# A change to a kernel

A Trainium2 kernel in raw Bass. Each change is traced through the code before it is run; then its result is given, and at the end why.

## The inputs

From the reference program:

~~~python
D_MODEL = 1024
BATCH = 1
SEQ = 512
DEPTH = 4
N_MIXERS = 3
EPS = 1e-6
CHUNK = 128
A_WIDTH = 2 * D_MODEL
A_GROUPS = 8
A_GROUP_DIM = A_WIDTH // A_GROUPS
HEAD_DIM = 128
B_HEADS = D_MODEL // HEAD_DIM
B_PATTERNS = ((128, 1), (512, 4), (2048, 16))
N_B_GROUPS = len(B_PATTERNS)
B_WIDTH = B_HEADS * HEAD_DIM
B_IN_WIDTH = 3 * N_B_GROUPS * B_WIDTH + B_WIDTH
ROPE_DIM = HEAD_DIM // 4
ROPE_THETA = 500000.0
POOL_SIZES = (2, 4, 8, 16)
N_POOL = len(POOL_SIZES)
C_WIDTH = 2 * D_MODEL
C_GROUP = C_WIDTH // N_POOL
N_A = (DEPTH + 2) // 3
N_B = (DEPTH + 1) // 3
N_C = DEPTH // 3
DEPTH_2 = 2
GRID_W = 64
CTX_LEN = 256
N_LAYERS_A = (DEPTH_2 + 2) // N_MIXERS
N_LAYERS_B = (DEPTH_2 + 1) // N_MIXERS
N_LAYERS_C = DEPTH_2 // N_MIXERS
N_MOD = 6
HEAD_DIM_2 = 64
N_HEADS = D_MODEL // (2 * HEAD_DIM_2)
V_HEAD_DIM = 2 * HEAD_DIM_2
Q_BLOCK = 128
ROPE_THETA_2 = 10000.0
D_FF = 4 * D_MODEL
HYENA_EMB_DIM = 33
HYENA_FILTER_ORDER = 64
HYENA_SHORT_WIDTH = 3
CONV_WIDTH = 31
def setup_inputs(seed=0):
    out = dict(first_inputs(seed))
    for name, value in second_inputs(seed + 1).items():
        if name != "x":
            out[name + "_2"] = value
    return out
def setup_inputs(seed=0):
    import zlib
    import numpy as np
    out = dict(_drawn_inputs(seed))
    spreads = {}
    factors = {'b_q_gain': 7.577,
     'b_k_gain': 6.677,
     'norm_mix_pre_2': 3.272,
     'norm_mix_post_2': 4.014,
     'norm_mlp_pre_2': 3.641,
     'norm_mlp_post_2': 4.183,
     'attn_lambda_2': 8.0,
     'attn_subln_2': 7.015,
     'hy_b_in_2': 5.621,
     'hy_b_short_2': 6.767,
     'hy_filt_freq_2': 5.085,
     'hy_b_out_2': 8.0}
    for name, (base, spread) in spreads.items():
        noise = np.random.default_rng([zlib.crc32(name.encode()), seed]).standard_normal(out[name].shape)
        drawn = base * np.exp(spread * noise) if base else spread * noise
        out[name] = jnp.asarray(drawn.astype(out[name].dtype))
    for name, factor in factors.items():
        out[name] = (out[name] * factor).astype(out[name].dtype)
    return out
~~~

## The kernel

This version passes the check below. Parts that the changes do not touch are left out, as marked.

~~~python
from contextlib import ExitStack
import numpy as np
import concourse.bass as bass
from concourse import mybir
F32 = mybir.dt.float32
F32R = mybir.dt.float32r
BF16 = mybir.dt.bfloat16
ALU = mybir.AluOpType
ACT = mybir.ActivationFunctionType
AX = mybir.AxisListType
P = 128
S = 512
D = 1024
KD = D // P
TT = S // P
# ... lines 16 to 18 left out
AW = 2 * D
# ... lines 20 to 30 left out
PACKS = [
    [("norm_gain", 4 * KD), ("a_v_gain", 2 * AW // P), ("c_scale", AW // P), ("b_q_gain", 3), ("b_k_gain", 3),
# ... lines 33 to 50 left out
class Signal:
    def __init__(self, sem, step, counted):
        self.sem, self.step, self.counted = sem, step, counted
        self.n, self.at = 0, {}
    def did(self, *event):
        self.n += self.step
        self.at[event] = self.n
        return self.sem, self.step
    def also(self, *event):
        self.at[event] = self.n
    def of(self, *event):
        return self.sem, (self.counted[event] if self.counted is not None else 1)
# ... lines 63 to 65 left out
    def then_inc(self, *a):
        return self
    def wait_ge(self, *a):
        return self
    def sem_inc(self, *a):
        return self
    def matmul(self, *a, **k):
        return self
# ... lines 74 to 90 left out
POST_ORDER = [1, 0, 3, 2, 5, 4, 7, 6]
BESIDE = [(fi, w) for fi in range(2) for w in range(2)]
def panels_of(I):
    src, at = [], {}
    def add(w, k0, n0, *name):
        at[name] = len(src)
        src.append(w.rearrange("(k p) n -> p k n", p=P)[:, k0:k0 + KD, n0:n0 + 256])
# ... lines 98 to 104 stand in the diff
                add(win, 0, q * 256, L, "u", q)
            for n in range(4):
                add(wout, half * KD, n * 256, L, "o", half, n)
    def mlp(L, l):
        for iq in range(4):
            for n in range(4):
                add(I["w_mlp_in_2"][l], 0, iq * D + n * 256, L, "i", iq, n)
# ... lines 112 to 123 left out
    for g in range(4):
        for n in range(2):
            add(I["c_w_in"][0], 0, g * 512 + n * 256, "C", "x", g, n)
        for n in range(2):
            add(I["c_w_in"][0], 0, AW + g * 512 + n * 256, "C", "z", g, n)
        at["C", "w", g] = len(src)
        src.append(I["c_w_grp"][0][g].rearrange("(k p) n -> p k n", p=P))
# ... lines 131 to 135 left out
        for part, name in enumerate("qkv"):
# ... lines 137 to 140 left out
    for m, part in H_PARTS:
# ... lines 142 to 145 left out
    return src, at
def setting(nc, ctx, I):
    E = Env()
# ... lines 149 to 153 left out
    E.x = sb("x", [P, KD, S])
    E.Yh, E.Yl = phase(("Yh", [P, KD, S], F32R), ("Yl", [P, KD, S], F32R))
    _, E.hdX = phase(("overYl7", [P, 2 * KD - 1, S], F32), ("hdX", [64, S], F32))
    E.fY, = phase(("fY", [P, 2 * KD, S], F32))
    E.wtH, _, E.pwH = phase(("wtH", [P, TT, 512], F32), ("overY1", [P, TT, S], F32), ("pwH", [P, 4, S], F32))
    sb("overY", [P, 2 * KD, S])
    E.Wr, = phase(("Wr", [P, SLOTS, 2048], F32))
    E.Wl = sb("Wl", [P, SLOTS, 2048], F32R)
    E.Wh = sb("Wh", [P, SLOTS, 2048], F32R)
    E.ones, E.ident = sb("ones", [P, P]), sb("ident", [P, P])
    E.PK = sb("PK", [P, NCOL])
    E.mod = sb("mod", [P, 112])
    E.GC = sb("GC", [P, 2, 5, KD])
    E.sc2 = sb("sc2", [P, KD, 2])
    E.eps = sb("eps", [P, 2])
    E.acc = sb("acc", [P, S])
    E.rc = sb("rc", [P, 2, TT])
    E.rs = sb("rs", [P, 2, S])
    E.sq = sb("sq", [P, 2, S])
    E.tmp = sb("tmp", [P, 4, S])
    E.ps = [ctx.enter_context(nc.psum_tensor(f"ps{b}", [P, S], F32)) for b in range(4)]
    E.psx = ctx.enter_context(nc.psum_tensor("psx", [P, 4, S], F32))
    E.psf = E.psx[:].rearrange("p b n -> p (b n)")
    E.tmpf = E.tmp[:].rearrange("p b n -> p (b n)")
    E.kspec = nc.dram_tensor("kspec", (2, TT, P, D), F32).ap()
    sb("line", [P, 16])
    with ExitStack() as over:
        E.Ah, E.Al = sb("Ah", [P, KD, S], F32R, over), sb("Al", [P, KD, S], F32R, over)
        E.stage, E.rows = phase(("stage", [P, TT, D], F32), ("rows", [P, 4, P], F32))
        E.vA, E.wsT, E.bA, E.szA, E.modw, E.macc, E.ssA, E.vst = phase(
            ("vA", [P, TT, AW], F32), ("wsT", [P, 8, P], F32), ("bA", [P, 8, P], F32), ("szA", [P, 2, S], F32),
            ("modw", [P, 2, 2, 512], F32), ("macc", [P, 512], F32), ("ssA", [P, 16], F32), ("vst", [P, 2, S], F32))
        E.QB, E.KB, E.VB, E.maskB, E.PB, E.ropeB, E.stB, E.PTB, E.szB = phase(
            ("QB", [P, 3, 2, S], F32), ("KB", [P, 3, 2, S], F32), ("VB", [P, 3, TT, 256], F32),
            ("maskB", [P, 4, 512], BF16), ("PB", [P, 2, 512], F32), ("ropeB", [32, 2, S], F32),
            ("stB", [P, B_UNITS, 4], F32), ("PTB", [P, 4, 512], F32), ("szB", [P, S], F32))
        E.xcC, E.s0C, E.s1C, E.Ch, E.Cl, E.szC, E.cntC = phase(
            ("xcC", [P, 2, S + 16], F32), ("s0C", [P, S + 16], F32), ("s1C", [P, S + 16], F32),
            ("Ch", [P, 4, S], F32R), ("Cl", [P, 4, S], F32R), ("szC", [P, 4, S], F32), ("cntC", [P, 4, S], F32))
        (E.QD1, E.KD1, E.VD1, E.QD0, E.KD0, E.VD0, E.Uh, E.Ul, E.PD, E.ropeD, E.stD, E.colF) = phase(
            ("QD1", [P, 2, S], F32), ("KD1", [P, 2, NK], F32), ("VD1", [P, TT + CT, 256], F32),
            ("QD0", [P, 2, S], F32), ("KD0", [P, 2, NK], F32), ("VD0", [P, TT + CT, 256], F32),
            ("Uh", [P, KD, CTX], F32R), ("Ul", [P, KD, CTX], F32R), ("PD", [P, 2, NK], F32),
            ("ropeD", [P, 2, S], F32), ("stD", [P, 24], F32), ("colF", [P, 16], F32))
        E.cst, E.xctx, E.csq, E.zF, E.kF, E.aF, E.hdF, E.w1F, E.w2F = phase(
            ("cst", [P, CT, D], F32), ("xctx", [P, KD, CTX], F32), ("csq", [P, 4, CTX], F32), ("zF", [33, S], F32),
            ("kF", [64, S], F32), ("aF", [64, S], F32), ("hdF", [64, 2, S], F32), ("w1F", [33, 64], F32), ("w2F", [64, 2, 64], F32))
        _, E.hsF, E.tabF = phase(("overD1", [P, 8, S], F32), ("hsF", [P, 2, 2, TT, 512], F32), ("tabF", [P, 2, TT, 256], F32))
        E.yt, = phase(("yt", [P, KD, S], F32))
        E.x0H, E.wH, _, E.uH = phase(("x0H", [P, KD, S], F32), ("wH", [P, KD, S], F32), ("over1", [P, 2, TT, 512], F32),
                                     ("uH", [P, 2, S + 2], F32))
    E.dlF, E.woF, E.decF, E.kcF = phase(("dlF", [P, D], F32), ("woF", [64, 2 * D], F32), ("decF", [P, 2, S], F32), ("kcF", [P, 2, 2, 512], F32))
    E.leave, = phase(("leave", [P, TT, D], F32))
    E.kS11, _, E.tabI, _, E.tabH, E.kS10, _, E.soH = phase(
        ("kS11", [P, 2, 2, 512], F32), ("overAh", [P, TT, S], F32), ("tabI", [P, 2, 2, 512], F32), ("over0", [P, TT + 2 * KD, S], F32),
        ("tabH", [P, 2, TT, 256], F32), ("kS10", [P, 2, 2, 512], F32), ("overu", [P, TT, 512], F32), ("soH", [P, 512], F32))
    _, E.sumH = phase(("over00", [P, 4 * KD + TT, S], F32), ("sumH", [P, 4, S], F32))
    E.kS0 = E.fY[:].rearrange("p (w h f) n -> p w h f n", w=2, h=2)[:, :, 1, :, :]
    E.p1D = E.rs[:].rearrange("p a n -> p (a n)")[:, 0:NK]
    E.rowA, E.sumA = E.rs[:, 1, 0:63], E.rs[:, 1, P:2 * P]
    E.wsr = E.vst[:].rearrange("p a n -> p (a n)").rearrange("p (g n) -> p g n", g=8)
    E.PT, E.gateB = (E.tmp, E.PTB), (E.sq[:, 0, :], E.szB[:])
    E.QD, E.KD, E.VD = (E.QD0, E.QD1), (E.KD0, E.KD1), (E.VD0, E.VD1)
    E.lamD = E.PD[:, 0, 0:256].rearrange("p (a n) -> p a n", a=4)
# ... lines 218 to 225 stand in the diff
def spectrum(E, n):
    t = (2, 10, 5, 13)[n]
    return E.fY[:, t:t + 3, :]
def back_bank(half, n):
    return n if half else (5, 7, 4, 6)[n]
def filtered(E, half, fi):
    return (E.kS10, E.kS11)[fi] if half else E.kS0[:, :, fi::2, :]
def pk(E, name, i):
    return E.PK[:, COL[name] + i:COL[name] + i + 1]
def shift(E, l, c, k, ctx=False):
# ... lines 236 to 238 left out
    E.signals = {n: Signal(s, step, counted and counted[n]) for n, (s, step) in sems.items()}
    E.T, E.X, E.HI, E.LO, E.A, E.V, E.G = (E.signals[n] for n in ("tile", "aux", "hi", "lo", "act", "dve", "pool"))
    E.RAW = [E.signals[f"raw{s}"] for s in range(SLOTS)]
    E.MODW = [E.signals["modw0"], E.signals["modw1"]]
    E.STK = [E.signals[f"stk{n}"] for n in range(4)]
# ... lines 244 to 247 left out
def sp_program(E, sp):
    LDX, T = E.signals["ld_x"], E.T
    for b in range(TT):
        sp.dma_start(E.stage[:, b, :], E.I["x"][0, b * P:(b + 1) * P, :]).then_inc(*LDX.did(b))
    for p, src in enumerate(E.panels):
# ... lines 253 to 255 left out
        sp.dma_start(E.Wr[:, s, :].rearrange("p (k n) -> p k n", k=src.shape[1]), src).then_inc(*E.RAW[s].did(p))
# ... lines 257 to 261 left out
def pool_program(E, pool):
    A, V, G, HI, LO, X = E.A, E.V, E.G, E.HI, E.LO, E.X
    x, tmp = E.x, E.tmp
    def split(p):
        s = p % SLOTS
        pool.wait_ge(*HI.of(p))
        for c in range(0, 2048, 512):
            part = slice(c, c + 512)
            last = pool.tensor_tensor(E.Wl[:, s, part], E.Wr[:, s, part], E.Wh[:, s, part].bitcast(F32), ALU.subtract)
        last.then_inc(*LO.did(p))
    def ahead(*name):
        p = E.at[name] + 2
        if p < len(E.panels):
            split(p)
    def norm(L, hi, lo, cols=S):
        for k in range(1, KD, 2):
            pool.wait_ge(*A.of("nh", L, k))
            pool.tensor_tensor(lo[:, k, :], tmp[:, k % 4, 0:cols], hi[:, k, :].bitcast(F32), ALU.subtract).then_inc(*G.did("h", L, k))
    def out(L, half):
        for n in range(4):
            ahead(L, "o", half, n)
    def mixer_a(L):
        norm(L, E.Ah, E.Al)
# ... lines 285 to 287 left out
        for n in range(8):
            ahead(L, "v", n)
        for half in range(2):
            for q in range(4 * half, 4 * half + 4):
                ahead(L, "z", q)
                ahead(L, "u", q)
            out(L, half)
    def mixer_b():
        norm("B", E.Ah, E.Al)
        for i in range(4):
            t = 0
            for g in range(3):
                for qk in range(2):
                    for f in range(2):
                        if t:
                            rope(i, t - 1)
                        if f == 0:
                            ahead("B", "qk", i, g, qk)
                        t += 1
            for g in range(3):
                ahead("B", "v", i, g)
                if g == 0:
                    rope(i, 11)
            ahead("B", "z", i)
# ... lines 312 to 321 left out
    def mixer_c():
        norm("C", E.Ah, E.Al)
        for g in range(4):
            for n in range(2):
                ahead("C", "x", g, n)
            for n in range(2):
                ahead("C", "z", g, n)
            ahead("C", "w", g)
            if g % 2:
                out("C", g // 2)
    def post(L, half=None):
# ... lines 333 to 336 left out
        if half is not None:
# ... lines 338 to 347 left out
    def attention():
        norm("D", E.Ah, E.Al)
        norm("U", E.Uh, E.Ul, CTX)
        for i in range(4):
            for name in "qkv":
                ahead("D", name, i)
# ... lines 354 to 361 left out
    def mlp(L, half=None):
        norm(L, E.Ah, E.Al)
        for iq in range(4):
            for n in range(4):
                ahead(L, "i", iq, n)
# ... lines 367 to 371 left out
    def hyena():
        norm("H", E.Ah, E.Al)
        def mirror(half, fi):
# ... lines 375 to 381 left out
            elif fi == 0:
# ... lines 383 to 396 left out
        for m, part in H_PARTS:
            ahead("H", "i", m, part)
# ... lines 399 to 425 left out
def pe_program(E, pe):
    T, X, A, V, G, LO = E.T, E.X, E.A, E.V, E.G, E.LO
    x, tmp, tmpf, sq, rc, rs, ones, ident, psx, psf = E.x, E.tmp, E.tmpf, E.sq, E.rc, E.rs, E.ones, E.ident, E.psx, E.psf
    Ah, Al, Yh, Yl = E.Ah, E.Al, E.Yh, E.Yl
    bank = [E.ps[b][:] for b in range(4)] + [psx[:, b, :] for b in range(4)]
    emptied = {}
    def into(b):
        if b in emptied:
            pe.wait_ge(*emptied[b])
    def begin(*name):
        pe.wait_ge(*LO.of(E.at[name]))
        return E.at[name]
    def used(p):
        T.also("used", p)
    def mm3(o, ah, al, bh, bl, first, last):
        pe.matmul(o, ah, bh, start=first, stop=False)
        pe.matmul(o, ah, bl, start=False, stop=False)
        return pe.matmul(o, al, bh, start=False, stop=last)
    def part(W, p, k, c0, c1, kt):
        return W[:, p % SLOTS, :].rearrange("p (k n) -> p k n", k=kt)[:, k, c0:c1]
    def tile_f(p, n, hi, lo, b, event, emptied_by, ready=None, kt=KD, cols=S):
        into(b)
        for k in range(kt):
            if ready:
                pe.wait_ge(*ready(k))
            m = mm3(bank[b][:, 0:cols], part(E.Wh, p, k, n * P, n * P + P, kt), part(E.Wl, p, k, n * P, n * P + P, kt),
                    hi[:, k, :], lo[:, k, :], k == 0, k == kt - 1)
        m.then_inc(*T.did(*event))
        emptied[b] = emptied_by
    def tile_t(p, pair, hi, lo, b, event, emptied_by):
        into(b)
        for j, t in enumerate(pair):
            for k in range(KD):
                m = mm3(bank[b][:, j * 256:(j + 1) * 256], hi[:, k, t * P:(t + 1) * P], lo[:, k, t * P:(t + 1) * P],
                        part(E.Wh, p, k, 0, 256, KD), part(E.Wl, p, k, 0, 256, KD), k == 0, k == KD - 1)
        m.then_inc(*T.did(*event))
        emptied[b] = emptied_by
    def first_f(L, p, banks, events, emptied_by):
        for b in banks:
            into(b)
        for k in range(KD):
            pe.wait_ge(*A.of("nh", L, k))
            for f, b in enumerate(banks):
                pe.matmul(bank[b], part(E.Wh, p, k, f * P, f * P + P, KD), Ah[:, k, :], start=(k == 0), stop=False)
                pe.matmul(bank[b], part(E.Wl, p, k, f * P, f * P + P, KD), Ah[:, k, :], start=False, stop=False)
            pe.wait_ge(*h_ready(L)(k))
            for f, b in enumerate(banks):
                m = pe.matmul(bank[b], part(E.Wh, p, k, f * P, f * P + P, KD), Al[:, k, :], start=False, stop=(k == KD - 1))
# ... lines 474 to 494 stand in the diff
        return lambda k: V.of(L, "y", half, k)
    def awake(n):
        into(5)
        for _ in range(n):
            pe.matmul(bank[5][:, 0:P], ident[:], ones[:], start=True, stop=True)
    def rms_sum(src, o, event, cols=S, classes=False):
        for t in range(cols // P):
            tokens = by_token(src)[:, t] if classes else src[:, t * P:(t + 1) * P]
# ... lines 503 to 508 left out
    def norm_sums(L, before):
        into(6)
# ... lines 511 to 513 left out
        emptied[6] = A.of("rsq", L)
        into(7)
# ... lines 516 to 518 left out
        emptied[7] = V.of("nt", L, 7)
        awake(7)
    def square_sum(k, event):
        for q in range(TT):
            m = pe.matmul(psx[32 * q:32 * q + 32, 2, 0:P], ones[:, 0:32], sq[:, k % 2, q * P:(q + 1) * P], start=(k == 0), stop=(k == KD - 1))
        m.then_inc(*X.did(*event))
    def root_spread(L):
        into(7)
# ... lines 527 to 530 left out
        emptied[7] = V.of("nt", L, 7)
    def out(L, half, done=0, beside_tile=None):
# ... lines 533 to 542 left out
    def preamble():
# ... lines 544 to 546 left out
        for k in range(KD):
            b = k % 4
            into(b)
            for t in range(TT):
                m = pe.transpose(bank[b][:, t * P:(t + 1) * P], E.stage[:, t, k * P:(k + 1) * P], ident[:])
            m.then_inc(*X.did("x_t", k))
            emptied[b] = V.of("x", k)
# ... lines 554 to 558 left out
        emptied[6] = A.of("rsq", "A0")
        pe.wait_ge(*E.signals["ld_rows"].of(sum(len(p) for p in PACKS) - 1))
        off = 0
        for n, p in enumerate(PACKS):
            r = sum(c for _, c in p)
# ... lines 564 to 566 left out
        emptied[4] = V.of("PK")
# ... lines 568 to 570 left out
    def mixer_a(L, j, before):
        if before:
            norm_sums(L, before)
        def mod_sum(nb):
            whos = (0, 1) if j == 0 and nb < 4 else (0,)
            if nb == 0:
                into(5)
            for who in whos:
                pe.wait_ge(*V.of("mac", L, nb, who))
                t = E.szA[:, 0, :] if who else E.macc[:]
                row = nb + 12 * who
                for r in range(4):
                    m = pe.matmul(psx[32 * r:32 * r + 32, 1, 0:P], E.rowA[:, 31 - row:63 - row], t[:, r * P:(r + 1) * P], start=(row == 0), stop=(row == 11))
                m.then_inc(*X.did("modsum", L, nb, who))
        def mod_turn(f):
            if f:
                pe.wait_ge(*V.of("modrow", L))
                pe.transpose(psx[:, 1, P:2 * P], E.sumA, ident[:]).then_inc(*X.did("modturn", L))
                emptied[5] = V.of("mod", L)
            else:
# ... lines 591 to 603 stand in the diff
            b = 2 + g // 4
            into(4 + b)
            m = pe.transpose(psx[:, b, (g % 4) * P:(g % 4) * P + P], E.wsr[:, g, :], ident[:])
            if g % 4 == 3:
                m.then_inc(*X.did(L, "wsT", g // 4))
                emptied[4 + b] = V.of(L, "wsT", g // 4)
        for half in range(2):
            for q in range(4 * half, 4 * half + 4):
                p = begin(L, "z", q)
                for f in range(2):
                    tile_f(p, f, Ah, Al, 2 + f, (L, "z", q, f), A.of(L, "z", q, f))
                    if q + f == 0:
                        mod_sum(3)
                used(p)
                for f in range(2):
                    into(4 + 2 * f)
# ... lines 620 to 623 left out
                    emptied[4 + 2 * f] = V.of(L, "mixr", q, f)
                p = begin(L, "u", q)
                for f in range(2):
                    tile_f(p, f, Ah, Al, f, (L, "u", q, f), V.of(L, "yu", q, f))
                used(p)
                if q < 7:
                    mod_sum(q + 4)
# ... lines 631 to 633 left out
    def mixer_b():
        QB, KB, VB, PB = E.QB, E.KB, E.VB, E.PB
        norm_sums("B", "A0")
        def ssq(i, t):
            r = t % 2
            into(4 + r)
            pe.wait_ge(*A.of("B", "sq", i, t))
            pe.matmul(psx[:, r, :], ones[:], sq[:, r, :], start=True, stop=True).then_inc(*X.did("B", "ssq", i, t))
            emptied[4 + r] = A.of("B", "sqrt", i, t)
        def qk(i, t):
            g, w, f = t // 4, t // 2 % 2, t % 2
            if f:
                p = E.at["B", "qk", i, g, w]
# ... lines 647 to 650 left out
            elif i or t >= 2:
                tile_f(p, f, Ah, Al, t % 3, ("B", "qk", i, t), A.of("B", "cp", i, t))
# ... lines 653 to 656 left out
        def value(i, n):
            g, u = n // 2, n % 2
            p = E.at["B", "v", i, g] if u else begin("B", "v", i, g)
            event = ("B", "v", i, g, u)
            tile_t(p, (2 * u, 2 * u + 1), Ah, Al, u, event, (V if g else A).of(*event))
            if u:
                used(p)
        def gate(i, f):
            p = E.at["B", "z", i] if f else begin("B", "z", i)
            tile_f(p, f, Ah, Al, f, ("B", "z", i, f), A.of("B", "zc", i, f))
            if f:
                used(p)
        def scores(i, u):
            hh, r = u // 4, u % 4
            b, c0 = 4 + u % 2, u % 4 * P
            into(b)
            if r == 0:
                pe.wait_ge(*G.of("B", "rope", i, 10 + hh))
            for q in range(4):
                t = max(q - 1, 0)
                pe.matmul(bank[b][32 * q:32 * q + 32, 0:256], QB[:, 0, hh, c0 + 32 * q:c0 + 32 * q + 32], near_keys(KB[:, 0, hh, :], t), start=True, stop=True)
            for g in (1, 2):
                m = pe.matmul(bank[b][:, (g + 1) * P:(g + 2) * P], QB[:, g, hh, c0:c0 + P], KB[:, g, hh, c0:c0 + P], start=True, stop=True)
            m.then_inc(*X.did("B", "s", i, u))
            emptied[b] = V.of("B", "sc", i, u)
        def flip(i, u):
            b = 6 + u % 2
            into(b)
            pe.wait_ge(*V.of("B", "pn", i, u))
            for n in range(4):
                m = pe.transpose(bank[b][:, n * P:(n + 1) * P], PB[:, u % 2, n * P:(n + 1) * P], ident[:])
            m.then_inc(*X.did("B", "flip", i, u))
            emptied[b] = A.of("B", "fe", i, u)
        def far(i, u):
            hh, r = u // 4, u % 4
            if r == 0:
                into(2 + hh)
# ... lines 694 to 697 left out
            for g in (1, 2):
                pe.matmul(bank[2 + hh][:, r * P:(r + 1) * P], VB[:, g, r, hh * P:(hh + 1) * P], E.PT[hh][:, r, (g + 1) * P:(g + 2) * P],
                          start=(r == 0 and g == 1), stop=False)
        def close(i, hh):
            for q in range(4):
                for c in range(2 if q else 1):
                    t = max(q - 1, 0) + c
                    m = pe.matmul(near(bank[2 + hh], q), VB[:, 0, t, hh * P:(hh + 1) * P], E.PT[hh][:, :, c * P + 32 * q:c * P + 32 * q + 32],
                                  start=False, stop=(q == 3 and c == 1))
            m.then_inc(*X.did("B", "pv", i, hh))
            emptied[2 + hh] = V.of("B", "yz", i, hh)
# ... lines 709 to 715 left out
        def part_out(c, k0, k1):
            p = E.at["B", "o", 0, c // 2]
            if c % 2 == 0 and k0 == 0:
                begin("B", "o", 0, c // 2)
            for k in range(k0, k1):
                if k == 0:
                    into(c)
                pe.wait_ge(*V.of("B", "y", 0, k))
                m = mm3(bank[c], part(E.Wh, p, k, c % 2 * P, c % 2 * P + P, KD), part(E.Wl, p, k, c % 2 * P, c % 2 * P + P, KD), Yh[:, k, :], Yl[:, k, :],
                        k == 0, k == KD - 1)
            if k1 == KD:
                m.then_inc(*T.did("B", "o", 0, c))
                emptied[c] = V.of("B", "o", 0, c)
        for i in range(4):
# ... lines 730 to 733 left out
            value(i, 0)
            ssq(i, 11)
            value(i, 1)
            for n in range(B_UNITS):
                if n < 4:
                    value(i, n + 2)
                elif n % 2 == 0:
# ... lines 741 to 747 left out
                elif n == 5:
# ... lines 749 to 751 left out
                elif n == 6:
# ... lines 753 to 759 left out
        for c in range(3):
            part_out(c, 7, 8)
            if c == 1:
                used(E.at["B", "o", 0, 0])
        tile_f(E.at["B", "o", 0, 1], 1, Yh, Yl, 3, ("B", "o", 0, 3), V.of("B", "o", 0, 3))
        used(E.at["B", "o", 0, 1])
        out("B", 0, 2)
    def mixer_c():
        norm_sums("C", "B")
        for g in range(4):
            for part_, by in (("x", "xc"), ("z", "z")):
                for n in range(2):
# ... lines 772 to 776 left out
                    for f in range(2):
                        c = 2 * n + f
                        tile_f(p, f, Ah, Al, c, ("C", part_, g, c), A.of("C", by, g, c))
# ... lines 780 to 829 left out
        emptied[b] = A.of("F", "odd" if e else "even", half, fi, w)
    def post(L, last, half=None):
# ... lines 832 to 841 left out
        emptied[7] = V.of("pt", L, 6)
# ... lines 843 to 854 left out
        emptied[6] = A.of("rsq", {"D": "M0", "M0": "H", "H": "M1"}[L])
# ... lines 856 to 863 left out
    def attention():
        norm_sums("D", "A3")
        hd = E.hdX[:].rearrange("p (i e) -> p e i", e=2)
        def tile(i, s):
# ... lines 868 to 879 left out
            elif s == 3:
                p = begin("D", "k", i)
                into(b)
                for f in range(2):
                    for k in range(KD):
                        if i + f == 0:
                            pe.wait_ge(*h_ready("U")(k))
# ... lines 887 to 964 left out
        def filt(half, t, r):
# ... lines 966 to 971 left out
            pe.matmul(bank[3], lhs, E.woF[:, r * D + c0:r * D + c0 + 512], start=True, stop=True).then_inc(*X.did("F", "w", half, t, r))
# ... lines 973 to 1009 left out
    def mlp(L, last, half=None):
# ... lines 1011 to 1026 left out
    def hyena():
# ... lines 1028 to 1039 left out
        def forward(half, fi, b0):
# ... lines 1041 to 1044 left out
            for w in range(2):
                for e in range(2):
                    b = b0 + 2 * w + e
                    into(b)
                    for k in (2 * e, 2 * e + 1):
                        m = pe.matmul(bank[b], E.tabH[:, w, k, fi * P:(fi + 1) * P], wt[:, k, :], start=(k == 2 * e), stop=(k == 2 * e + 1))
                    emptied[b] = V.of("H", "pre" if e else "ys", half, fi)
            m.then_inc(*X.did("H", "f", half, fi))
        def back(half, n, b):
            into(b)
            for e in range(2):
                for w in range(2):
                    for fi in range(2):
                        m = pe.matmul(bank[b][:, e * 256:(e + 1) * 256], filtered(E, half, fi)[:, e, w, n * P:(n + 1) * P],
                                      E.tabI[:, w, fi, e * 256:(e + 1) * 256], start=(w + fi == 0), stop=(w + fi == 2))
            m.then_inc(*X.did("H", "b", half, n))
            emptied[b] = V.of("H", "y", 0, 4 * half + n)
        nb = 0
        for m, part_ in H_PARTS:
# ... lines 1064 to 1066 left out
            else:
                for f in range(2):
                    tile_f(p, f, Ah, Al, (nb + f) % 4, ("H", "i", m, part_, f), A.of("H", "u", m, part_, f))
# ... lines 1070 to 1092 left out
    def output():
        for q in range(2):
            pe.wait_ge(*V.of("px", "M1", 4 * q + 2))
            pe.wait_ge(*G.of("px", "M1", 4 * q + 3))
            for t in range(TT):
                b = (4, 5, 6, 3, 0, 1, 2, 7)[4 * q + t]
                into(b)
                for k in range(4):
                    m = pe.transpose(bank[b][:, k * P:(k + 1) * P], x[:, 4 * q + k, t * P:(t + 1) * P], ident[:])
# ... lines 1102 to 1121 left out
def act_program(E, act):
    T, X, A, V, G, HI, RAW, MODW, STK = E.T, E.X, E.A, E.V, E.G, E.HI, E.RAW, E.MODW, E.STK
    x, tmp, tmpf, sq, rc, rs, psx, psf, ps, eps, acc = E.x, E.tmp, E.tmpf, E.sq, E.rc, E.rs, E.psx, E.psf, E.ps, E.eps, E.acc
    Yh = E.Yh
    I = E.I
    def split(p):
        s = p % SLOTS
        act.wait_ge(*RAW[s].of(p))
        act.activation(E.Wh[:, s, :], E.Wr[:, s, :], ACT.Copy).then_inc(*HI.did(p))
    def ahead(*name):
        p = E.at[name] + 2
        if p < len(E.panels):
            split(p)
# ... lines 1135 to 1142 left out
    def root(L, summed, cols=S):
        act.wait_ge(*X.of("summed", summed))
        act.activation(rs[:, 0, 0:cols], psx[:, 1 if L == "U" else 2, 0:cols], ACT.Sqrt, bias=eps[:, 0:1], scale=1.0 / D).then_inc(*A.did("rsq", L))
    def norm(L, hi, free, bias=None, summed=True, cols=S, half=None):
        if summed and L != "A0":
            root(L, summed, P)
        elif not summed and L != "U":
# ... lines 1150 to 1152 left out
        for k in range(KD):
            t = tmp[:, k % 4, 0:cols]
            act.wait_ge(*V.of("nt", L, k))
            if bias and k % 2:
                act.activation(hi[:, k, :], t, ACT.Identity, bias=bias(k)).then_inc(*A.did("nh0", L, k))
                act.activation(t, t, ACT.Identity, bias=bias(k)).then_inc(*A.did("nh", L, k))
            elif bias:
                act.activation(hi[:, k, :], t, ACT.Identity, bias=bias(k)).then_inc(*A.did("nh", L, k))
            else:
                act.activation(hi[:, k, :], t, ACT.Copy).then_inc(*A.did("nh", L, k))
        if half is not None:
            halves(half, 3)
    def out(L, half, squares, src, before):
        for n in range(4):
# ... lines 1167 to 1171 left out
            if squares:
                for f in range(2):
# ... lines 1174 to 1177 left out
                    act.activation(sq[:, c % 2, :], src[:, c, :], ACT.Square).then_inc(*A.did(L, "osq", c))
# ... lines 1179 to 1181 left out
            ahead(L, "o", half, n)
            if beside and n == 2:
                root("U", "U", CTX)
    def context(n):
        for k in range(4 * n, 4 * n + 4):
# ... lines 1187 to 1189 left out
            act.activation(E.csq[:, k % 4, :], E.xctx[:, k, :], ACT.Square).then_inc(*A.did("U", "csq", k))
    def preamble():
# ... lines 1192 to 1201 left out
        for k in range(KD):
# ... lines 1203 to 1205 left out
            act.activation(sq[:, k % 2, :], x[:, k, :], ACT.Square).then_inc(*A.did("xsq", k))
# ... lines 1207 to 1214 left out
    def mixer_a(L, j, before, y_before):
        ssA = E.ssA
# ... lines 1217 to 1221 left out
        act.dma_start(E.bA[:].rearrange("p g n -> p (g n)"),
                      I["a_b_s"][j].rearrange("g i -> (g i)").partition_broadcast(P)).then_inc(*E.signals["ld_a"].did(L, "bs"))
        norm(L, E.Ah, before, summed=None if before else L)
        if not before:
            condition()
        def mod_load(nb, kp):
            src = I["w_mod_2"][j].rearrange("(k p) n -> p k n", p=P)[:, 2 * kp:2 * kp + 2, nb * 512:nb * 512 + 512]
# ... lines 1229 to 1257 stand in the diff
                mod_load(q + 4, 0)
                mod_load(q + 4, 1)
                for f in range(2):
                    act.wait_ge(*T.of(L, "z", q, f))
                    if q:
                        act.wait_ge(*V.of(L, "szr", q - 1, f))
                    elif f == 0:
                        act.wait_ge(*X.of("modsum", L, 3, 0 if j else 1))
                    act.activation(E.szA[:, f, :], ps[2 + f][:], ACT.Silu).then_inc(*A.did(L, "z", q, f))
                ahead(L, "z", q)
                if q == 7 and L == "A3":
                    load_context()
                mod_load(q + 4, 2)
                mod_load(q + 4, 3)
# ... lines 1272 to 1277 left out
                ahead(L, "u", q)
# ... lines 1279 to 1283 left out
    def mixer_b():
# ... lines 1285 to 1291 left out
        norm("B", E.Ah, "A0", summed=None)
# ... lines 1293 to 1298 left out
        def qk(i, t):
# ... lines 1300 to 1302 left out
            elif i:
                act.wait_ge(*V.of("B", "y", 0, 2 * (i - 1)))
            act.activation(sq[:, t % 2, :], ps[t % 3][:], ACT.Square).then_inc(*A.did("B", "sq", i, t))
            if t >= 3:
                act.wait_ge(*V.of("B", "qk", i, t - 3))
            elif i:
                act.wait_ge(*X.of("B", "pv", i - 1, 0))
            act.activation(tmp[:, t % 3, :], ps[t % 3][:], ACT.Copy).then_inc(*A.did("B", "cp", i, t))
            if t % 2 == 0:
                ahead("B", "qk", i, t // 4, t // 2 % 2)
        def value(i, u):
            act.wait_ge(*T.of("B", "v", i, 0, u))
            for r in (2 * u, 2 * u + 1):
                for q in range(4):
                    m = act.activation(E.VB[32 * r:32 * r + 32, 0, q, :], ps[u][32 * q:32 * q + 32, r % 2 * 256:r % 2 * 256 + 256], ACT.Copy)
            m.then_inc(*A.did("B", "v", i, 0, u))
        def exp(i, u):
            act.wait_ge(*V.of("B", "nm", i, u))
            act.activation(PB[:, u % 2, :], PB[:, u % 2, :], ACT.Exp, bias=stB[:, u, 1:2], scale=scale,
                           accum_out=stB[:, u, 2:3]).then_inc(*A.did("B", "exp", i, u))
# ... lines 1323 to 1330 left out
        def gate_in(i, f):
# ... lines 1332 to 1334 left out
            elif i:
# ... lines 1336 to 1346 left out
        for i in range(4):
# ... lines 1348 to 1353 left out
            ahead("B", "v", i, 0)
            sqrt(i, 11)
            value(i, 0)
            value(i, 1)
            for n in range(B_UNITS):
# ... lines 1359 to 1363 left out
                if n in (1, 3):
                    ahead("B", "v", i, (n + 1) // 2)
                if n == 5:
                    ahead("B", "z", i)
# ... lines 1368 to 1377 left out
    def mixer_c():
# ... lines 1379 to 1381 left out
        norm("C", E.Ah, "B", summed=None)
        for g in range(4):
            for n in range(2):
                for c in (2 * n, 2 * n + 1):
# ... lines 1386 to 1389 left out
                    if c == 2 * n:
                        ahead("C", "x", g, n)
# ... lines 1392 to 1395 left out
            for n in range(2):
                for c in (2 * n, 2 * n + 1):
# ... lines 1398 to 1401 left out
                    if c == 2 * n:
                        ahead("C", "z", g, n)
            for c in range(4):
# ... lines 1405 to 1408 left out
                if c == 1:
                    ahead("C", "w", g)
# ... lines 1411 to 1425 left out
    def post(L, last, half=None):
# ... lines 1427 to 1430 left out
        for i, k in enumerate(POST_ORDER):
# ... lines 1432 to 1434 left out
            act.activation(sq[:, i % 2, :], x[:, k, :], ACT.Square).then_inc(*A.did("psq", L, i))
# ... lines 1436 to 1451 left out
    def attention():
# ... lines 1453 to 1476 left out
        def exp(g, r):
# ... lines 1478 to 1484 left out
            act.activation(p1D if r else PD[:, g % 2, :], psf[:, 2 * S * r:2 * S * r + NK], ACT.Exp, bias=stD[:, o + 2 + r:o + 3 + r], scale=0.125,
                           accum_out=stD[:, o + 4 + r:o + 5 + r]).then_inc(*A.did("D", "exp", g, r))
# ... lines 1487 to 1497 left out
        for n in range(D_UNITS + 3):
# ... lines 1499 to 1514 left out
            if 1 <= n <= D_UNITS and (n - 1) % TT == 3:
# ... lines 1516 to 1519 left out
                act.activation(sq[:, 0, :], ps[2][:], ACT.Square).then_inc(*A.did("D", "hs", h))
# ... lines 1521 to 1533 left out
    def mlp(L, l, summed, last, half=None):
# ... lines 1535 to 1585 left out
        for m, part in H_PARTS:
# ... lines 1587 to 1659 left out
def dve_program(E, dve):
    T, X, A, V, G, MODW = E.T, E.X, E.A, E.V, E.G, E.MODW
    x, tmp, sq, rc, rs, psx, psf, ps, eps, acc, mod, GC, yt = (
        E.x, E.tmp, E.sq, E.rc, E.rs, E.psx, E.psf, E.ps, E.eps, E.acc, E.mod, E.GC, E.yt)
# ... lines 1664 to 1674 left out
    def root(L, cols=S):
# ... lines 1676 to 1678 left out
    def norm(L, gain, hi, lo, summed=True, src=x, cols=S, bias=None):
# ... lines 1680 to 1689 left out
        def low(k):
            dve.wait_ge(*A.of("nh", L, k))
# ... lines 1692 to 1695 left out
        for k in range(KD):
            if k >= 4 and k % 2:
                dve.wait_ge(*G.of("h", L, k - 4))
            t, a, b = tmp[:, k % 4, 0:cols], src[:, k, :], r
# ... lines 1700 to 1704 left out
    def out_x(L, half, final, beside_tile=None):
# ... lines 1706 to 1708 left out
        for c in range(8):
# ... lines 1710 to 1716 left out
            if final:
                square(L, c)
# ... lines 1719 to 1722 left out
    def square(L, c):
        dve.wait_ge(*A.of(L, "osq", c))
        dve.wait_ge(*(V.of("acc1", L, c - 1) if c else V.of("acc0", L)))
        dve.tensor_tensor(acc[:], acc[:], sq[:, c % 2, :], ALU.add).then_inc(*V.did("acc1", L, c))
    def out_y(L, half, bias=None, add=None, squares=True):
# ... lines 1728 to 1730 left out
        for c in range(8):
# ... lines 1732 to 1736 left out
            elif bias:
# ... lines 1738 to 1740 left out
            if squares:
                square(L, c)
        if squares:
            V.also("acc", L)
    def low(src, k, hi_done, event):
        dve.wait_ge(*hi_done)
        dve.tensor_tensor(Yl[:, k, :], src, Yh[:, k, :].bitcast(F32), ALU.subtract).then_inc(*V.did(*event))
# ... lines 1748 to 1763 left out
    def mixer_a(L, j, layer, before):
        vA, wsT, bA, szA, ssA, vst, macc, modw = E.vA, E.wsT, E.bA, E.szA, E.ssA, E.vst, E.macc, E.modw
# ... lines 1766 to 1768 left out
        norm(L, lambda k: pk(E, "norm_gain", layer * KD + k), E.Ah, E.Al, not before)
        dve.memset(ssA[:, 0:4], 0.0).then_inc(*V.did("ss0", L))
# ... lines 1771 to 1774 left out
        def mod_use(nb, kp):
            whos = (0, 1) if j == 0 and nb < 4 else (0,)
            dve.wait_ge(*MODW[kp % 2].of(L, nb, kp))
            for r in range(2):
                k = 2 * kp + r
                w = modw[:, kp % 2, r, :]
                for who in whos:
                    t = szA[:, 0, :] if who else macc[:]
                    if k == 0:
                        if nb:
                            dve.wait_ge(*X.of("modsum", L, nb - 1, who if nb <= 4 and j == 0 and who else 0))
                        dve.tensor_scalar(t, w, E.sc2[:, k, who:who + 1], None, ALU.mult).then_inc(*V.did("mac", L, nb, who, k))
                    else:
                        dve.wait_ge(*V.of("mac", L, nb, who, k - 1))
                        dve.scalar_tensor_tensor(t, w, E.sc2[:, k, who:who + 1], t, ALU.mult, ALU.add).then_inc(*V.did("mac", L, nb, who, k))
# ... lines 1790 to 1812 stand in the diff
        rv = ssA[:, 12:16]
        dve.wait_ge(*A.of(L, "vrms"))
        dve.reciprocal(rv, rv).then_inc(*V.did(L, "rv"))
        dve.wait_ge(*V.of(L, "rv"))
        for half in range(2):
            for q in range(4 * half, 4 * half + 4):
                for f in range(2):
                    dve.wait_ge(*(X.of(L, "mix", q - 1, f) if q else X.of(L, "wsT", 1)))
                    dve.tensor_tensor(vst[:, f, :].rearrange("p (t n) -> p t n", t=TT), vA[:, :, q * 256 + f * P:q * 256 + f * P + P],
                                      rv.rearrange("p (t a) -> p t a", a=1).to_broadcast([P, TT, P]), ALU.mult).then_inc(*V.did(L, "vs", q, f))
                for kp in range(4):
                    mod_use(q + 4, kp)
# ... lines 1825 to 1843 left out
    def modulation(L, j, c):
# ... lines 1845 to 1850 left out
        elif c == 1:
# ... lines 1852 to 1857 left out
    def mixer_b():
# ... lines 1859 to 1861 left out
        norm("B", lambda k: pk(E, "norm_gain", KD + k), E.Ah, E.Al, False)
# ... lines 1863 to 1865 left out
        def rest(i, t):
# ... lines 1867 to 1879 left out
            elif i and t == 0:
# ... lines 1881 to 1886 left out
        def value(i, n):
            g, u = n // 2, n % 2
            dve.wait_ge(*T.of("B", "v", i, g, u))
            dve.tensor_copy(VB[:, g, 2 * u:2 * u + 2, :], ps[u][:].rearrange("p (t n) -> p t n", t=2)).then_inc(*V.did("B", "v", i, g, u))
        def scores(i, u):
# ... lines 1892 to 1894 left out
            elif i:
# ... lines 1896 to 1912 left out
        for i in range(4):
# ... lines 1914 to 1918 left out
            for n in range(B_UNITS):
                if n < 4:
                    value(i, n + 2)
# ... lines 1922 to 1926 left out
    def mixer_c():
# ... lines 1928 to 1931 left out
        norm("C", lambda k: pk(E, "norm_gain", 2 * KD + k), E.Ah, E.Al, False)
        dve.wait_ge(*E.signals["ld_c"].of())
        dve.wait_ge(*V.of("pads"))
        for g in range(4):
            for c in range(4):
                r = c % 2
                src = xcC[:, r, :]
                for step in range(g + 1):
# ... lines 1940 to 1942 left out
                    dve.tensor_tensor(dst[:, 16:], src[:, 16:], src[:, 16 - sh:16 + S - sh], ALU.add).then_inc(*V.did())
                    src = dst
                dve.wait_ge(*V.now())
                dve.tensor_tensor(tmp[:, c, :], src[:, 16:], cntC[:, g, :], ALU.mult).then_inc(*V.did())
# ... lines 1947 to 2193 left out
        for m, part in H_PARTS:
# ... lines 2195 to 2257 left out
def build(nc, I, out):
    with ExitStack() as ctx:
        E = setting(nc, ctx, I)
        E.out = out
        sems = {n: (ctx.enter_context(nc.semaphore(n)), step) for n, step in SIGNALS}
        E.pins = ctx.enter_context(nc.semaphore("pins"))
# ... lines 2264 to 2271 left out
        signals(E, sems, {n: s.at for n, s in E.signals.items()})
# ... lines 2273 to 2344 left out
~~~

## The check

Each version is built for the chip and then run in the instruction-level simulator with its race detector on. The run must end, and the outputs must be finite and agree with the reference within bounds. A version can fail by a data race, a semaphore race, a deadlock, NaN or inf, wrong values, a read of memory that it has not written, or a refusal by the build. The simulator fills memory that was never written with NaN and refuses most reads of bytes that still belong to an earlier tile.

## Change 1, to the kernel above

~~~diff
--- before.py
+++ after.py
@@ -98,7 +98,8 @@
     def mixer_a(L, j):
         win, wout = I["a_w_in"][j], I["a_w_out"][j]
         for n in range(8):
-            add(win, 0, AW + n * 256, L, "v", n)
+            at[L, "v", n] = len(src)
+            src.append(win.rearrange("(k p) n -> p k n", p=P)[:, n % 2 * TT:n % 2 * TT + TT, AW + n // 2 * 512:AW + n // 2 * 512 + 512])
         for half in range(2):
             for q in range(4 * half, 4 * half + 4):
                 add(win, 0, 2 * AW + q * 256, L, "z", q)
@@ -218,8 +219,6 @@
     E.panels, E.at = panels_of(I)
     E.I = I
     return E
-def v_bank(n, u):
-    return 2 * u if n == 0 else 2 * ((n + 1) % 2) + u
 D_FIRST = [0, 1, 2, 4, 3, 5, 6, 7]
 def d_bank(i, s):
     return (0, 1, 3, 2, 7, 3, 7, 3)[s] if i == 0 else 3
@@ -474,21 +473,36 @@
                 if k == KD - 1:
                     m.then_inc(*T.did(*events[f]))
                     emptied[b] = emptied_by[f]
-    def first_t(L, p):
+    def wide_tiles(L, n, p):
+        m, h = n // 2, n % 2
         for t in range(TT):
-            into(t)
-        for k in range(KD):
-            pe.wait_ge(*A.of("nh", L, k))
+            if h == 0:
+                into(t)
+            for k in range(TT):
+                a = 4 * h + k
+                w = (part(E.Wh, p, k, 0, S, TT), part(E.Wl, p, k, 0, S, TT))
+                r = mm3(bank[t], Ah[:, a, t * P:(t + 1) * P], Al[:, a, t * P:(t + 1) * P], w[0], w[1], a == 0, a == KD - 1)
+            if h:
+                r.then_inc(*T.did(L, "v", m, t))
+                emptied[t] = V.of(L, "v", m, t)
+            elif t == 1:
+                yield
+    def first_wide(L, n, p):
+        for t in range(TT):
+            if n == 0:
+                into(t)
+        for k in range(TT):
+            a = 4 * n + k
+            pe.wait_ge(*A.of("nh", L, a))
             for t in range(TT):
                 for W in (E.Wh, E.Wl):
-                    pe.matmul(bank[t][:, 0:256], Ah[:, k, t * P:(t + 1) * P], part(W, p, k, 0, 256, KD), start=(k == 0 and W is E.Wh), stop=False)
-            pe.wait_ge(*h_ready(L)(k))
+                    pe.matmul(bank[t], Ah[:, a, t * P:(t + 1) * P], part(W, p, k, 0, S, TT), start=(a == 0 and W is E.Wh), stop=False)
+            pe.wait_ge(*h_ready(L)(a))
             for t in range(TT):
-                m = pe.matmul(bank[t][:, 0:256], Al[:, k, t * P:(t + 1) * P], part(E.Wh, p, k, 0, 256, KD), start=False, stop=(k == KD - 1))
-                if k == KD - 1 and t % 2:
-                    m.then_inc(*T.did(L, "v", 0, t // 2))
-        for t in range(TT):
-            emptied[t] = V.of(L, "v", 0, t // 2)
+                m = pe.matmul(bank[t], Al[:, a, t * P:(t + 1) * P], part(E.Wh, p, k, 0, S, TT), start=False, stop=(a == KD - 1))
+                if a == KD - 1:
+                    m.then_inc(*T.did(L, "v", 0, t))
+                    emptied[t] = V.of(L, "v", 0, t)
     def h_ready(L):
         return lambda k: (G if k % 2 else V).of("h", L, k)
     def y_ready(L, half):
@@ -591,13 +605,11 @@
                 mod_sum(11)
         for n in range(8):
             p = begin(L, "v", n)
-            if n == 0:
-                first_t(L, p)
+            if n < 2:
+                first_wide(L, n, p)
             else:
-                for u in range(2):
-                    tile_t(p, (2 * u, 2 * u + 1), Ah, Al, v_bank(n, u), (L, "v", n, u), V.of(L, "v", n, u))
-                    if n % 2 + u == 0:
-                        mod_sum(n // 2 - 1)
+                for _ in wide_tiles(L, n, p):
+                    mod_sum(n // 2 - 1)
             used(p)
         pe.wait_ge(*G.of("cm", L))
         for g in range(8):
@@ -1229,29 +1241,30 @@
             if nb or kp >= 2:
                 act.wait_ge(*V.of("modr", L, *((nb, kp - 2) if kp >= 2 else (nb - 1, kp + 2))))
             act.dma_start(E.modw[:, kp % 2, :, :], src).then_inc(*MODW[kp % 2].did(L, nb, kp))
-        for n in range(8):
-            q = n % 2
-            if n < 2:
-                mod_load(0, 2 * n)
-            if n == 0:
-                mod_load(0, 1)
-            for u in range(2):
-                b = v_bank(n, u)
-                act.wait_ge(*T.of(L, "v", n, u))
-                if n >= 2:
-                    act.wait_ge(*V.of("ss", L, n - 2))
-                for jj in range(2):
-                    t = 2 * u + jj
-                    if n + u:
-                        act.wait_ge(*A.of(L, "vq", n if u else n - 1, (2 * u + jj - 2) % 4))
-                    act.activation(sq[:, jj, 0:256], ps[b][:, jj * 256:(jj + 1) * 256] if n else ps[b + jj][:, 0:256], ACT.Square,
-                                   accum_out=ssA[:, 4 + 4 * q + t:5 + 4 * q + t]).then_inc(*A.did(L, "vq", n, t))
-                if n and u == 0:
-                    mod_load(n // 2, 2 * q + 1)
-                elif 0 < n < 7:
-                    mod_load((n + 1) // 2, 2 * (1 - q))
-            ahead(L, "v", n)
-        act.wait_ge(*V.of("ss", L, 7))
+        def square(m, t):
+            act.wait_ge(*T.of(L, "v", m, t))
+            if m >= 2:
+                act.wait_ge(*V.of("ss", L, m - 2))
+            if m + t >= 2 or m:
+                act.wait_ge(*A.of(L, "vq", m if t >= 2 else m - 1, (t - 2) % 4))
+            act.activation(sq[:, t % 2, :], ps[t][:], ACT.Square, accum_out=ssA[:, 4 + 4 * (m % 2) + t:5 + 4 * (m % 2) + t]).then_inc(*A.did(L, "vq", m, t))
+        def mod_next(n):
+            if n < 16:
+                mod_load(n // 4, n % 4)
+        mod_next(0)
+        mod_next(1)
+        for m in range(TT):
+            mod_next(4 * m + 2)
+            ahead(L, "v", 2 * m)
+            mod_next(4 * m + 3)
+            square(m, 0)
+            square(m, 1)
+            mod_next(4 * m + 4)
+            ahead(L, "v", 2 * m + 1)
+            square(m, 2)
+            square(m, 3)
+            mod_next(4 * m + 5)
+        act.wait_ge(*V.of("ss", L, 3))
         act.activation(ssA[:, 12:16], ssA[:, 0:4], ACT.Sqrt, bias=eps[:, 0:1], scale=1.0 / AW).then_inc(*A.did(L, "vrms"))
         for half in range(2):
             for q in range(4 * half, 4 * half + 4):
@@ -1790,23 +1803,21 @@
                     if k == KD - 1:
                         V.also("mac", L, nb, who)
             V.also("modr", L, nb, kp)
-        for n in range(8):
-            q = n % 2
-            for u in range(2):
-                b = v_bank(n, u)
-                dve.wait_ge(*T.of(L, "v", n, u))
-                dve.wait_ge(*A.of(L, "vq", n, 2 * u + 1))
-                for jj in range(2):
-                    dve.tensor_scalar(vA[:, 2 * u + jj, n * 256:(n + 1) * 256], ps[b][:, jj * 256:(jj + 1) * 256] if n else ps[b + jj][:, 0:256], 1.0, None,
-                                      ALU.mult).then_inc(*V.did(L, "v", n, u))
-                if u:
-                    dve.wait_ge(*(V.of("ss", L, n - 1) if n else V.of("ss0", L)))
-                    dve.tensor_tensor(ssA[:, 0:4], ssA[:, 0:4], ssA[:, 4 + 4 * q:8 + 4 * q], ALU.add).then_inc(*V.did("ss", L, n))
-                if n:
-                    mod_use(n // 2, 2 * q + u)
-                elif u:
-                    mod_use(0, 0)
-                    mod_use(0, 1)
+        def value(m, t):
+            dve.wait_ge(*T.of(L, "v", m, t))
+            dve.wait_ge(*A.of(L, "vq", m, t))
+            dve.tensor_scalar(vA[:, t, m * S:(m + 1) * S], ps[t][:], 1.0, None, ALU.mult).then_inc(*V.did(L, "v", m, t))
+        for m in range(TT):
+            mod_use(m, 0)
+            mod_use(m, 1)
+            value(m, 0)
+            mod_use(m, 2)
+            value(m, 1)
+            mod_use(m, 3)
+            value(m, 2)
+            value(m, 3)
+            dve.wait_ge(*(V.of("ss", L, m - 1) if m else V.of("ss0", L)))
+            dve.tensor_tensor(ssA[:, 0:4], ssA[:, 0:4], ssA[:, 4 + 4 * (m % 2):8 + 4 * (m % 2)], ALU.add).then_inc(*V.did("ss", L, m))
         for g in range(2):
             dve.wait_ge(*X.of(L, "wsT", g))
             dve.tensor_copy(wsT[:, 4 * g:4 * g + 4, :].rearrange("p g n -> p (g n)"), psx[:, 2 + g, :]).then_inc(*V.did(L, "wsT", g))
~~~

### Trace

1. The hunks in diff order.
- `panels_of`: each "v" panel becomes a half of K (4 row blocks) by 512 columns. There are still eight, under the names `L,"v",n`.
- `v_bank` is removed.
- PE helpers: `first_t` becomes `first_wide`, and `wide_tiles` is added. Both use PSUM banks 0-3, slots of `Wh`/`Wl`, and T events `(L,"v",m,t)`.
- PE loop: `first_wide` runs for n<2 and `wide_tiles` afterwards, with `mod_sum` at a yield and `used(p)` after each panel.
- ACT: `square(m,t)`, `mod_next` and two `ahead` calls per m touch `sq`, `ssA`, `modw`, RAW, HI and MODW.
- DVE: `value(m,t)`, `mod_use` and the `ss` add touch `vA`, `ssA` and the V events.

2. Panel shapes. n=0 takes row blocks 0:4 and columns AW+0..512. n=1 takes 4:8 with the same columns. n=7 takes 4:8 and AW+1536..2048. Each panel is 4*512 = 2048 elements, which fits a slot. The load rearranges `Wr` by `src.shape[1]` = 4, and PE reads with `kt=TT` = 4 and c1=512. The layouts agree, and element-wise splits do not depend on the layout. This closes.

3. Accumulation. Bank t receives a=0..3 from panel 2m and a=4..7 from panel 2m+1. `start` is true only at a==0 (and only for `Wh` in `first_wide`), and `stop` only at a==7. One output is 512 fp32, a whole 2 KiB bank, so no second group shares it. The Trainium skill's PSUM page says a first_mm matmul clears the written bits of the whole bank for the quadrants written, then the rest add. Between the two halves only `mod_sum` intervenes, and it writes `psx[...,1,...]`, which is bank 5. The sums are intact.

4. Bank reuse. At n=2, `into(0)` waits V(L,"v",0,0), which `first_wide` set at a==7. At n=3, h is 1 and no wait is needed, because the group is still open. DVE's `value` waits `A.of(L,"vq",m,t)`, so ACT and DVE do not read one bank together. The z tiles use banks 2 and 3, with `emptied` at V(L,"v",3,t). This closes.

5. Modulation order: can ACT and DVE block each other? In m=0 ACT loads (0,0) and (0,1). Load (0,2) waits modr(0,0), which DVE gives before any `value`. Load (0,3) waits modr(0,1), also before `value(0,0)`. After two squares, load (1,0) waits modr(0,2), which follows `value(0,0)`, whose square is done. After four squares, load (1,1) waits modr(0,3), after `value(0,1)`. For m=1, `mod_use(1,0)` waits modsum(0), which PE issues at panel 2 after t=1. Panel 2 was split by `ahead(L,"v",0)`. At m=3, `mod_next(16)` and `mod_next(17)` do nothing, and loads 4 onward come at q=0. No cycle appears.

6. `ssA` and `sq`. Column group 4+4*(m%2)+t is rewritten at m=2 after `V.of("ss", L, 0)`. The add for m follows the vq(m,3) wait. `sq[:, t%2]` waits on the vq two tiles back: m=0,t=2 waits vq(0,0), and m=1,t=0 waits vq(0,2). `vrms` waits ss 3, the last. This closes.

7. Panel release: what does `used(p)` record now? `T.also` stores `self.at[event] = self.n`, the count after the last T increment already traced. In the passing code every panel ended with a `T.did`, so the stored count covered its last matmul. In the new code, `first_wide` with n=0 reaches only a=3, so `if a == KD - 1` never holds and nothing increments T. `wide_tiles` with h=0 runs no `then_inc` either, only the yield. `mod_sum` increments X, not T. So for even n, `used` stores the count from before the panel.

8. Numbers. Panel ("A0","v",0) leads the panel list as far as printed, and the printed PE preamble increments X rather than T. On those lines `T.n` is 0, so `used` for v0 is 0. For m=1, panel v2 is released at the count of T(0,3), the end of v1. v4 is released at T(1,3) and v6 at T(2,3).

9. Who consumes `used`? Lines 253-255, before the raw load, are left out. `split` on ACT waits only `RAW[s].of(p)` before overwriting `Wh[:, s]`, and Pool waits only `HI.of(p)` before overwriting `Wl[:, s]`. Neither of these two waits is itself on PE, so the release by `used` would reach those slots through the load's wait in the sync program. With that wait on `used` of p-SLOTS, the load of panel SLOTS into slot 0 has a wait that zero satisfies. SLOTS itself is not printed.

10. Could another order save the slot? Take SLOTS=3. `Wh` for v3 is written at `ahead(L,"v",1)`, after square(0,1), which waits T(0,1), hence after v0's matmuls. TensorE matmuls finish in program order, so `Wh` and `Wl` are covered. `Wr` is not. The DMA of v3 writes `Wr[:, 0, :]` while the reads of v0 by `act.activation(E.Wh..., E.Wr...)` and Pool's subtract are ordered only before LO(v0). PE waits LO(v0) in `begin`, but no T increment after that is required by the DMA. The two DMAs into slot 0 are themselves unordered too: the Trainium skill's DMA page says two DMAs on one queue are not ordered, and only the full completion count is. If SLOTS is 2, the case is worse: `ahead(L,"v",0)` precedes square(0,0), so `Wh` of slot 0 may be rewritten under PE's reads of v0.

11. Later panels repeat it. With SLOTS=3, the load of v5 is released at T(0,3), the end of v1, while LO(v2) is awaited only by PE's following `begin`. Nothing ties that T count to Pool's read of `Wr` for v2. There it may often be harmless in time. At v0 the wait is empty, and the overlap needs no unlucky schedule.

12. Side effect: `RAW[0]` is also shared by the loads of v0 and v3 in flight together, so the wait for v0 can be met by increments of either. That is a semaphore race from the same cause. The overlapping writes and reads of `Wr` start as soon as the second load is issued, so the data race ranks first.

13. Weighing. Shapes, accumulation, banks, modulation and statistics close. The release count of even v panels does not, since no T increment ends them. The forecast is unordered access to the weight slot, first at the load that reuses v0's slot, with the semaphore race as the nearest alternative. The unseen wait in lines 253-255 is the remaining uncertainty.

Verdict before the run: it fails with a data race (chance of passing: 8 in 100).

### Result

The version failed with a data race.

~~~text
RaceCondition: Single-core race (core 0)
WRITE(Wr) without proper synchronization with prior op WRITE(Wr) that updates raw0 to 16, but this WRITE only waited on raw0 >= 0. Both are SDMA packets (numbered per (queue, engine) ring, over the whole run, in the order their producers registered them): prior is packets on HWDGE queue of SP (qSPDynamicHW) engines 0,1,2,3,4,5,6,7,8,9,10,11,12,13,14,15 (#4 on engine 0); current is packets on HWDGE queue of SP (qSPDynamicHW) engines 0,1,2,3,4,5,6,7,8,9,10,11,12,13,14,15 (#7 on engine 0): same ring (engine 0), but no packet from #4 up to (not including) #7 carries DMB or WB, and a bit on the lat [cut]
Prior Instruction I-54 :  SP DMACopy out=[dt.float32@Wr_set:[[6144, 128], [512, 4], [1, 512]]] in=[dt.float32@in_a_w_in_dram_set+2048:[[6144, 128], [786432, 4], [1, 512]]] queue=qSPDynamicHW mode=Copy oob_is_err=True cce_op=AluOpType.bypass single_packet=False ant_dge_precooked=True  update:S[raw0]+=16
Current Instruction I-58 :  SP DMACopy wait:S[tile]>=0 out=[dt.float32@Wr_set:[[6144, 128], [512, 4], [1, 512]]] in=[dt.float32@in_a_w_in_dram_set+3148288:[[6144, 128], [786432, 4], [1, 512]]] queue=qSPDynamicHW mode=Copy oob_is_err=True cce_op=AluOpType.bypass single_packet=False ant_dge_precooked=True  update:S[raw0]+=16
~~~

## Trying a fix

Step 7 found it: I-58's `S[tile]>=0` is the empty release that `used` stored for v0, since `first_wide` with n=0 gives no T increment. I-54 is the v0 load on `raw0`. `wide_tiles` with h=0 needs the same increment on its last matmul.

~~~diff
--- before.py
+++ after.py
@@ -488,4 +488,6 @@
             elif t == 1:
                 yield
+            elif t == TT - 1:
+                r.then_inc(*T.did(L, "half", m))
     def first_wide(L, n, p):
         for t in range(TT):
@@ -504,4 +506,6 @@
                     m.then_inc(*T.did(L, "v", 0, t))
                     emptied[t] = V.of(L, "v", 0, t)
+                elif a == TT - 1 and t == TT - 1:
+                    m.then_inc(*T.did(L, "half", 0))
     def h_ready(L):
         return lambda k: (G if k % 2 else V).of("h", L, k)
~~~

Every v panel now ends in a T increment. The v3 load waits for v0's last matmul, which follows `LO`, `HI` and `raw0` for v0, so both the slot and the semaphore are ordered. Four counts are added per `mixer_a`, and all T targets are recounted through `did`. No cycle appears, because each half panel completes without the load it releases. A fault hidden behind this early stop remains possible. Chance of passing: 85 in 100.

The patched version passed the check.

The pass confirms that the two added increments are enough for the check. The run was in the simulator, not on a chip. The patch cures the fault: each half panel's last matmul now carries a T increment for `used` to record. It gives up no printed overlap and no part of the change. The two hunks ran together, so neither is proven alone. The odd v panels already end in increments at `a == KD - 1`.

## Why change 1 failed

`used(p)` records a count and raises nothing, so it stands for the end of a panel only if that panel's last matmul, or a later one traced before `used`, increments T. Before the change `first_t` and `tile_t` did so for every v panel. The Trainium skill's DMA page supplies the other half: a later DMA on the same queue is not ordered after an earlier one's write, and only the full completion count orders them. A chip would be exposed too: v3 can overwrite v0's weights before they are split (not run).

The trace in hindsight. Steps 7 to 10 decided it and hold. Steps 9 and 10 rested on the unprinted raw-load wait and on a supposed SLOTS of 3; the message bears out both with its wait on `tile` and its pair of loads, v0 and v3, in one slot. Step 8's count, taken from the printed lines alone, is settled by the same zero. The semaphore race of step 12 and the early release of step 11 were not reported separately; in the patched version each half panel's own increment follows its splits, which closes both.

To carry over. When an accumulation group is stretched over two weight panels and the semaphore increment moves to the group's end, check that each panel still has an increment on its last matmul, or on a later one traced before the release records the current count. Work out the count for the first panel by hand: a wait for zero orders nothing.
